# A change to a kernel

A Trainium2 kernel in Tile. Each change is traced through the code before it is run; then its result is given, and at the end why.

## The inputs

From the reference program:

~~~python
D_MODEL = 1024
BATCH = 1
SEQ = 1024
DEPTH = 2
N_EVEN = (DEPTH + 1) // 2
N_ODD = DEPTH // 2
LRU_WIDTH = D_MODEL // 2
LRU_HEADS = 8
LRU_HEAD_DIM = LRU_WIDTH // LRU_HEADS
LRU_CONV = 4
LRU_C = 8.0
LRU_MIN_RAD = 0.9
LRU_MAX_RAD = 0.999
SC_WIDTH = D_MODEL // 2
SC_CONV = 3
EVEN_IN = 2 * LRU_WIDTH + 3 * SC_WIDTH
SGU_WIDTH = D_MODEL // 2
SGU_HEADS = 8
SGU_HEAD_DIM = SGU_WIDTH // SGU_HEADS
CHUNK = 128
FOX_HEADS = 8
FOX_HEAD_DIM = 64
FOX_WIDTH = FOX_HEADS * FOX_HEAD_DIM
Q_BLOCK = 128
ODD_IN = 2 * SGU_WIDTH + 3 * FOX_WIDTH + FOX_HEADS
D_FF = 2816
FFN_CONV = 3
EPS = 1e-6
kernel_name = "hybrid_rglru_shortconv_sgu_fox_block"
_drawn_inputs = setup_inputs
def setup_inputs(seed: int = 0) -> dict:
    key = jax.random.key(seed)
    ks = jax.random.split(key, 32)
    f32 = jnp.float32
    def dense(k, shape, fan_in):
        return jax.random.normal(k, shape, f32) * fan_in ** -0.5
    def gain(k, shape):
        return 1.0 + 0.05 * jax.random.normal(k, shape, f32)
    def bias(k, shape):
        return 0.1 * jax.random.normal(k, shape, f32)
    a_c = jax.random.uniform(ks[9], (N_EVEN, LRU_WIDTH), f32, LRU_MIN_RAD, LRU_MAX_RAD)
    s_base = a_c ** (1.0 / LRU_C)
    lru_lambda = jnp.log(s_base) - jnp.log1p(-s_base)
    return {
        "x": jax.random.normal(ks[0], (BATCH, SEQ, D_MODEL), f32),
        "mix0_norm": gain(ks[1], (N_EVEN, D_MODEL)),
        "mix0_w_in": dense(ks[2], (N_EVEN, D_MODEL, EVEN_IN), D_MODEL),
        "lru_conv_w": dense(ks[3], (N_EVEN, LRU_CONV, LRU_WIDTH), LRU_CONV),
        "lru_conv_b": bias(ks[4], (N_EVEN, LRU_WIDTH)),
        "lru_wa": dense(ks[5], (N_EVEN, LRU_HEADS, LRU_HEAD_DIM, LRU_HEAD_DIM), LRU_HEAD_DIM),
        "lru_ba": bias(ks[6], (N_EVEN, LRU_WIDTH)),
        "lru_wx": dense(ks[7], (N_EVEN, LRU_HEADS, LRU_HEAD_DIM, LRU_HEAD_DIM), LRU_HEAD_DIM),
        "lru_bx": bias(ks[8], (N_EVEN, LRU_WIDTH)),
        "lru_lambda": lru_lambda,
        "sconv_w": dense(ks[10], (N_EVEN, SC_CONV, SC_WIDTH), SC_CONV),
        "sconv_b": bias(ks[11], (N_EVEN, SC_WIDTH)),
        "mix0_w_out": dense(ks[12], (N_EVEN, LRU_WIDTH + SC_WIDTH, D_MODEL), LRU_WIDTH + SC_WIDTH),
        "mix1_norm": gain(ks[13], (N_ODD, D_MODEL)),
        "mix1_w_in": dense(ks[14], (N_ODD, D_MODEL, ODD_IN), D_MODEL),
        "sgu_norm": gain(ks[15], (N_ODD, SGU_WIDTH)),
        "sgu_w": dense(ks[16], (N_ODD, SGU_HEADS, CHUNK, CHUNK), CHUNK),
        "sgu_b": 1.0 + bias(ks[17], (N_ODD, SGU_HEADS, CHUNK)),
        "fox_bf": bias(ks[18], (N_ODD, FOX_HEADS)),
        "mix1_w_out": dense(ks[19], (N_ODD, SGU_WIDTH + FOX_WIDTH, D_MODEL), SGU_WIDTH + FOX_WIDTH),
        "ffn_norm": gain(ks[20], (DEPTH, D_MODEL)),
        "ffn_up": dense(ks[21], (DEPTH, D_MODEL, 2 * D_FF), D_MODEL),
        "ffn_conv_w": dense(ks[22], (DEPTH, FFN_CONV, 2 * D_FF), FFN_CONV),
        "ffn_conv_b": bias(ks[23], (DEPTH, 2 * D_FF)),
        "ffn_down": dense(ks[24], (DEPTH, D_FF, D_MODEL), D_FF),
        "final_norm": gain(ks[25], (D_MODEL,)),
    }
def setup_inputs(seed=0):
    import zlib
    import numpy as np
    out = dict(_drawn_inputs(seed))
    spreads = {}
    factors = {'lru_ba': 6.802, 'lru_bx': 4.326, 'sgu_norm': 5.299, 'fox_bf': 4.769}
    for name, (base, spread) in spreads.items():
        noise = np.random.default_rng([zlib.crc32(name.encode()), seed]).standard_normal(out[name].shape)
        drawn = base * np.exp(spread * noise) if base else spread * noise
        out[name] = __import__('jax').numpy.asarray(drawn.astype(out[name].dtype))
    for name, factor in factors.items():
        out[name] = (out[name] * factor).astype(out[name].dtype)
    return out
~~~

## The kernel

This version passes the check below. Parts that the changes do not touch are left out, as marked.

~~~python
from contextlib import ExitStack, nullcontext
import concourse.bass as bass
import concourse.tile as tile
from concourse import mybir
from concourse.masks import make_identity
from concourse._compat import with_exitstack
F32 = mybir.dt.float32
F32R = mybir.dt.float32r
AF = mybir.ActivationFunctionType
ALU = mybir.AluOpType
AX = mybir.AxisListType
PSUM = bass.MemoryType.PSUM
DRAM = bass.MemoryType.DRAM
P = 128
T = 1024
H = 512
D = 1024
DC = 8
NH = 8
HD = 64
DFF = 2816
NF = DFF // P
EPS = 1e-6
LEAD = 16
TICK = 5
BANKS = {"S": 2, "pf": 3, "pt": 2, "acc": 1}
LAG = 2
EARLY = 3
NTH = 3
NWST = 2
MARKS = [LEAD, 49, 84, 122, 163, 200, 243, 263, 300]
LRU_C = 8.0
GROUPS = {0: [(0, 8), (8, 6), (14, 8)], 1: [(0, 8), (8, 6), (14, 4), (18, 4)]}
HALF = (slice(0, H), slice(H, T))
START = [(a[0], int(a[1])) for a in "r0 r1 s0 r2 s1 p0 r3 s2 p1 s3 p2 w0 p3".split()]
A_STEPS = ((), (0,), (1,), (2,), (3,), (4,), (5,), (6, 7))
def run(*gens):
    for g in gens:
        for _ in g:
            pass
def weave(main, fill, pace, done=0, stop=None):
    for pos in main:
        want = pace(pos)
        while done < want and fill is not None:
            if next(fill, "end") == "end":
                fill = None
            done += 1
        if stop is not None and pos >= stop:
            break
    if fill is not None:
        run(fill)
class Weights:
    def __init__(self, nc, pool, plan):
        self.nc, self.pool, self.plan = nc, pool, plan
        self.eng = nc.vector
        self.more = None
        self.raw, self.ready = [], {}
        self.n_dma = self.n_conv = self.n_get = self.n_take = 0
        self.n_ring = 0
    def _dma(self):
        n = NWST + (self.more is not None)
        while self.n_dma < min(self.n_conv + n, len(self.plan)):
            key, ap = self.plan[self.n_dma]
            k, m = ap.shape[1], ap.shape[2]
            if self.more is not None and self.n_dma % 3 == 2:
                w = self.more.tile([P, DC, P], F32, tag="wst2", name=f"wst{self.n_dma}")
            else:
                w = self.pool.tile([P, DC, P], F32, tag="wst", bufs=NWST, name=f"wst{self.n_dma}")
            self.nc.sync.dma_start(w[:, :k, :m], ap)
            self.raw.append((w, k, m))
            self.n_dma += 1
    def pair(self):
        n = self.n_ring
        self.n_ring += 1
        if self.more is not None and n % 5 > 2:
            return [self.more.tile([P, DC, P], F32R, tag=t, bufs=2, name=f"{t}x{n}")
                    for t in ("wh2", "wl2")]
        return [self.pool.tile([P, DC, P], F32R, tag=t, bufs=3, name=f"{t}{n}")
                for t in ("wh", "wl")]
    def ahead(self, depth=3, eng=None):
        self._dma()
        while self.n_conv < min(self.n_get + depth, len(self.plan)):
# ... lines 83 to 85 left out
            wh, wl = self.pair()
            self.nc.scalar.copy(wh[:, :k, :m], w[:, :k, :m])
            (eng or self.eng).tensor_tensor(
                wl[:, :k, :m], w[:, :k, :m], wh[:, :k, :m].bitcast(F32), op=ALU.subtract)
# ... lines 90 to 93 left out
    def get(self, key, depth=3):
        assert self.plan[self.n_get][0] == key, (self.plan[self.n_get][0], key)
        self.ahead(depth)
        r = self.ready.pop(self.n_get)
        self.n_get += 1
        return r
    def take(self, key):
        assert self.plan[self.n_take][0] == key + "*", (self.plan[self.n_take][0], key)
        self._dma()
        self.n_take += 1
        return self.raw[self.n_take - 1][0]
    def done(self):
        self.n_conv += 1
        self.n_get += 1
        self._dma()
@with_exitstack
def trunk(ctx: ExitStack, tc: tile.TileContext, x, mix0_norm, mix0_w_in, lru_conv_w, lru_conv_b,
# ... lines 111 to 117 left out
    def win(w, c0):
        return w[0, :, c0:c0 + P].rearrange("(k p) m -> p k m", p=P)
# ... lines 120 to 133 left out
        def dn(h, f0, n):
            for oc in range(DC):
                plan.append((f"{ly}d{h}{f0}{oc}",
                             ffn_down[ly, f0 * P:(f0 + n) * P, oc * P:(oc + 1) * P]
                             .rearrange("(k p) m -> p k m", p=P)))
# ... lines 139 to 151 left out
        def p_sgu(c):
            plan.append((f"1g{c}", win(mix1_w_in, 512 + c * P)))
            plan.append((f"1u{c}", win(mix1_w_in, c * P)))
        def p_qkv(c):
            for i, nm in enumerate("qkv"):
                plan.append((f"1{nm}{c}", win(mix1_w_in, 1024 + 512 * i + c * P)))
# ... lines 158 to 167 left out
    cp = ctx.enter_context(tc.tile_pool(name="const", bufs=1))
    wpool = ctx.enter_context(tc.tile_pool(name="wp", bufs=1))
    tmp = ctx.enter_context(tc.tile_pool(name="tmp", bufs=1))
    dram = ctx.enter_context(tc.tile_pool(name="dr", bufs=1, space=DRAM))
    W = Weights(nc, wpool, plan)
    def t4(name):
        return tmp.tile([P, T], F32, tag="t4", bufs=4, name=name)
    def t2(name):
        return tmp.tile([P, H], F32, tag="t2", bufs=4, name=name)
    def pbig(name):
        return psum["big"].tile([P, T], F32, tag="big", name=name)
    psum = {}
    def open_psum(name):
        psum["one"] = None
        psum["cms"] = [tc.tile_pool(name=f"{t}{name}", bufs=n, space=PSUM)
                       for t, n in (("big", 2), ("sml", 4))]
        psum["big"], psum["sml"] = [cm.__enter__() for cm in psum["cms"]]
    def close_psum():
        for cm in psum["cms"][::-1]:
            cm.__exit__(None, None, None)
    open_psum("a")
    def psml(name):
        if psum["one"]:
            return psum["one"](name)
        return psum["sml"].tile([P, H], F32, tag="sml", name=name)
    eps = cp.tile([P, 1], F32, name="eps")
    dve.memset(eps, EPS)
    junk = cp.tile([P, 1], F32, name="junk")
    act.activation(junk, eps, AF.Abs_reciprocal_sqrt)
    ident = cp.tile([P, P], F32, name="ident")
    make_identity(nc, ident)
    ones = cp.tile([P, P], F32, name="ones")
    pool.memset(ones, 1.0 / D)
    def load_rows(name, groups):
        n = sum(r for _, r in groups)
        raw = t2(f"raw_{name}")[:, :P]
        at, offs = 0, []
        for ap, r in groups:
            nc.sync.dma_start(raw[at:at + r, :], ap)
            offs.append(at)
            at += r
        t = cp.tile([P, n], F32, name=f"par_{name}")
        return t, offs, raw, n
    def turn_rows(t, offs, raw, n):
        ps = psml("pt")
        pe.transpose(ps[:, :n], raw[:n, :], ident[:n, :n])
        dve.tensor_copy(t, ps[:, :n])
        return t
    def r1(ap):
        return ap.rearrange("a (c p) -> (a c) p", p=P)
    AH = cp.tile([P, DC, T], F32R, name="AH")
    AL = cp.tile([P, DC, T], F32R, name="AL")
    st = {"hT": None, "pool": None}
    def open_h(name):
        st["pool"] = tc.tile_pool(name=f"h_{name}", bufs=1, side="right")
        p = st["pool"].__enter__()
        st["hT"] = p.tile([P, DC, T], F32, name=f"hT_{name}")
    def close_h():
        st["pool"].__exit__(None, None, None)
        st["hT"] = None
    hdr = dram.tile([P, DC, T], F32, name="hdr")
    class Norm:
        def __init__(self, half, gcol, name, put=False):
            self.h, self.gcol, self.name = half, gcol, f"{name}{half}"
            self.put = put
            self.hT = st["hT"]
            self.ss = None
        def sq(self, c):
            s = HALF[self.h]
            t = self.ss = (t2(f"ss_{self.name}") if c == 0 else self.ss)
            if c == 0:
                act.activation(t, self.hT[:, c, s], AF.Square)
            else:
                q = t2(f"sq_{self.name}{c}")
                act.activation(q, self.hT[:, c, s], AF.Square)
                dve.tensor_tensor(t, t, q, op=ALU.add)
        def rstd(self):
            ps = psml(f"ms_{self.name}")
            pe.matmul(ps, ones, self.ss, start=True, stop=True)
            r0, q = t2(f"r0_{self.name}"), t2(f"q_{self.name}")
            act.activation(r0, ps, AF.Abs_reciprocal_sqrt, bias=eps)
            dve.scalar_tensor_tensor(q, ps, EPS, r0, op0=ALU.add, op1=ALU.mult)
            dve.scalar_tensor_tensor(q, q, -0.5, r0, op0=ALU.mult, op1=ALU.mult)
            dve.scalar_tensor_tensor(r0, q, 1.5, r0, op0=ALU.add, op1=ALU.mult)
            self.r = r0
        def chunk(self, c, eng=None):
            s = HALF[self.h]
            y = self.hT[:, c, s] if self.put else t2(f"y_{self.name}{c}")
            dve.scalar_tensor_tensor(y, self.hT[:, c, s], self.gcol(c), self.r,
                                     op0=ALU.mult, op1=ALU.mult)
            split(AH[:, c, s], AL[:, c, s], y, eng or (pool if c % 2 else dve))
        def rest(self):
            self.rstd()
            for c in range(DC):
                self.chunk(c, dve)
    def rsqrt_set():
        act.activation(junk, eps, AF.Abs_reciprocal_sqrt)
    def split(h, l, src, eng=None):
        return (act.copy(h, src),
                (eng or dve).tensor_tensor(l, src, h.bitcast(F32), op=ALU.subtract))
    def proj_half(ps, w, s, hook=None):
        wh, wl = w
        for k in range(DC):
            for i, (a, b) in enumerate(((wh, AH), (wh, AL), (wl, AH))):
                pe.matmul(ps, a[:, k], b[:, k, s], start=(k == 0 and i == 0),
                          stop=(k == DC - 1 and i == 2))
            if k == 3 and hook is not None:
                hook()
    def proj(key):
        w = W.get(key)
        ps = pbig(key)
        for s in HALF:
            proj_half(ps[:, s], w, s)
        return ps
    def proj_two(k1, k2, hook=None, between=None):
        w1, w2 = W.get(k1), W.get(k2)
        p1, p2 = pbig(k1), pbig(k2)
        for h, s in enumerate(HALF):
            for p_, w in ((p1, w1), (p2, w2)):
                proj_half(p_[:, s], w, s, hook)
                hook = None
            if h == 0 and between is not None:
                between()
        return p1, p2
    def conv(dst, src, taps, bias):
        n = len(taps)
        act.activation(dst, src, AF.Identity, scale=taps[n - 1], bias=bias)
        for j in range(n - 2, -1, -1):
            dl = n - 1 - j
            dve.scalar_tensor_tensor(dst[:, dl:], src[:, :T - dl], taps[j], dst[:, dl:],
                                     op0=ALU.mult, op1=ALU.add)
    def cols(t, off, n=1):
        return lambda c: t[:, off + c:off + c + 1]
    order = [s for s in ("mix0", "ffn0", "mix1", "ffn1") if s in stages] + ["fin"]
    sp_cm = tc.tile_pool(name="start", bufs=1)
    spl = sp_cm.__enter__()
    g0 = spl.tile([P, D], F32, name="g0")
    xs_, last = [], {}
    class Start:
        def __init__(self, half):
            self.h = half
            self.ss = spl.tile([P, 4, 4], F32, name=f"sss{half}")
        def load(self, tt):
            xt = spl.tile([P, D], F32, tag="x", bufs=5, name=f"x{tt}")
            nc.sync.dma_start(xt, x[tt * P:(tt + 1) * P, :])
            xs_.append(xt)
        def root(self, tt):
            y = t4(f"xn{tt}")
            sm = self.ss[:, tt % 4]
            v, r, q = sm[:, 1:2], sm[:, 2:3], sm[:, 3:4]
            act.activation(y, xs_[tt], AF.Square, accum_out=sm[:, 0:1])
            dve.tensor_scalar(v, sm[:, 0:1], 1.0 / D, EPS, op0=ALU.mult, op1=ALU.add)
            act.activation(r, v, AF.Abs_reciprocal_sqrt)
            dve.tensor_tensor(q, v, r, op=ALU.mult)
            dve.scalar_tensor_tensor(q, q, -0.5, r, op0=ALU.mult, op1=ALU.mult)
            dve.scalar_tensor_tensor(r, q, 1.5, r, op0=ALU.add, op1=ALU.mult)
            return y, r
        def scale(self, tt, y, r):
            dve.scalar_tensor_tensor(y, xs_[tt], r, g0, op0=ALU.mult, op1=ALU.mult)
        def put(self, tt, y):
            for q_ in range(2):
                ps = psml(f"xp{tt}{q_}")
                for i in range(4):
                    c = 4 * q_ + i
                    pe.transpose(ps[:, i * P:(i + 1) * P], y[:, c * P:(c + 1) * P], ident)
                src = ps.rearrange("p (i t) -> p i t", i=4)
                dst = slice(4 * q_, 4 * q_ + 4), slice(tt * P, (tt + 1) * P)
                last["act"] = act.copy(AH[:, dst[0], dst[1]], src)
                last["dve"] = dve.tensor_tensor(
                    AL[:, dst[0], dst[1]], src, AH[:, dst[0], dst[1]].bitcast(F32),
                    op=ALU.subtract)
        def rest(self):
            t0 = 4 * self.h
            if self.h == 0:
                warm = psml("warm")
                for _ in range(12):
                    pe.matmul(warm[:, :P], ident, ident, start=True, stop=True)
            ys = {}
            for op, i in START:
                if op == "r":
                    ys[i] = self.root(t0 + i)
                elif op == "s":
                    self.scale(t0 + i, *ys[i])
                elif op == "p":
                    self.put(t0 + i, ys[i][0])
                elif self.h == 0:
                    W.ahead(1, pool)
            if self.h == 1:
                turn_rows(*par_rows)
                sp_cm.__exit__(None, None, None)
    norm = [Start(0), Start(1)]
    for tt in range(4):
        norm[0].load(tt)
        if tt == 0:
            nc.sync.dma_start(g0, mix0_norm.partition_broadcast(P))
    W._dma()
    par_rows = load_rows("a", [
# ... lines 365 to 373 left out
    for tt in range(4, 8):
        norm[0].load(tt)
    norm[0].rest()
    class Out:
        def __init__(self, ly):
            self.ly = ly
            open_h(f"o{ly}")
            self.hT = st["hT"]
            if ly:
                for s in HALF:
                    for c in range(DC):
                        nc.sync.dma_start(self.hT[:, c, s], hdr[:, c, s])
            g = gcols[order[order.index(f"mix{ly}") + 1]]
            self.norms = [Norm(h, g, f"no{ly}", put=True) for h in range(2)]
        def residual(self, oc):
            xc = t4(f"xc{oc}").rearrange("p (n c) -> p n c", n=DC)
            nc.sync.dma_start(xc, x[:, oc * P:(oc + 1) * P].rearrange("(n p) c -> p n c", p=P))
            for h in range(2):
                ps = psml(f"xr{oc}{h}")
                for i in range(4):
                    pe.transpose(ps[:, i * P:(i + 1) * P], xc[:, 4 * h + i], ident)
                act.copy(self.hT[:, oc, HALF[h]], ps)
        def evict(self, ps, h, oc):
            s, hT = HALF[h], self.hT
            if h == 1 and oc == 0:
                self.norms[0].rstd()
            dve.tensor_tensor(hT[:, oc, s], ps, hT[:, oc, s], op=ALU.add)
            nc.sync.dma_start(hdr[:, oc, s], hT[:, oc, s])
            self.norms[h].sq(oc)
            for c in A_STEPS[oc] if h else ():
                self.norms[0].chunk(c)
        def block(self, h, oc):
            ps = psml(f"op{self.ly}{h}{oc}")
            proj_half(ps, W.get(f"{self.ly}o{h}{oc}"), HALF[h])
            return ps
    def out_proj0(y_rest):
# ... lines 410 to 412 left out
        for oc in range(DC):
            w = W.get(f"0o0{oc}")
            if oc < DC - 1:
                o_.residual(oc + 1)
            ps = psml(f"op00{oc}")
            proj_half(ps, w, HALF[0])
            if oc == 0:
# ... lines 420 to 424 left out
        for oc in range(DC):
            o_.evict(o_.block(1, oc), 1, oc)
        return o_.norms
    cw = {}
    def load_cw(ly):
        w = [ffn_conv_w[ly, k].rearrange("(c p) -> c p", p=P) for k in range(3)]
        b = ffn_conv_b[ly].rearrange("(c p) -> c p", p=P)
        rows = (load_rows(f"c{ly}0", [(w[0], 44), (w[1], 44)]),
                load_rows(f"c{ly}1", [(w[2], 44), (b, 44)]))
        def turn():
            cw[ly] = [turn_rows(*r) for r in rows]
        return turn
    hid = [dram.tile([P, NF, T], F32, name=f"hid{i}") for i in range(2)]
    def ffn(ly, norms):
        after = order[order.index(f"ffn{ly}") + 1]
        taps = [cols(cw[ly][0], 0), cols(cw[ly][0], 44), cols(cw[ly][1], 0)]
        bias = cols(cw[ly][1], 44)
        fp = tc.tile_pool(name=f"ffn{ly}", bufs=1)
        pl = fp.__enter__()
        TH = pl.tile([P, 3, 4, H], F32R, name=f"TH{ly}")
        TL = pl.tile([P, 3, 4, H], F32R, name=f"TL{ly}")
        fd_cm = tc.tile_pool(name=f"fd{ly}", bufs=1)
        fd = fd_cm.__enter__()
        A0, A1 = HALF
        Y = {"11": [t[:, 0:4, A0] for t in (AH, AL)], "21": [t[:, 4:8, A0] for t in (AH, AL)],
# ... lines 450 to 454 left out
        def prep_a(f):
            w = ws[f] = {"g": W.take(f"{ly}g{f}"), "v": W.take(f"{ly}v{f}"), "a": W.pair()}
            split(*w["a"], w["g"])
        def prep_s(f, n):
            w = ws[f]
            g, v = w["g"], w["v"]
            if n == 0:
                s1 = w["s1"] = (t2(f"s1{ly}{f}") if w2[0] is None else
                                w2[0].tile([P, H], F32, tag="s1", bufs=2, name=f"s1{ly}{f}")
                                ).rearrange("p (k m) -> p k m", k=4)
                dve.tensor_tensor(s1, v[:, 0:4], v[:, 4:8], op=ALU.add)
                dve.tensor_tensor(v[:, 0:4], g[:, 0:4], v[:, 0:4], op=ALU.subtract)
            else:
                dve.tensor_tensor(g[:, 0:4], w["s1"], g[:, 0:4], op=ALU.subtract)
                dve.tensor_tensor(g[:, 4:8], g[:, 4:8], g[:, 0:4], op=ALU.subtract)
        def prep_b(f):
            w = ws[f]
            w["b"] = W.pair()
            low = split(*w["b"], w["g"])[1]
            W.done()
            return low
        def prep_c(f):
            w = ws[f]
            w["c"] = W.pair()
            split(*w["c"], w["v"])
            W.done()
        def prep_d(f):
            w = ws[f]
            w["d"] = [fd.tile([P, 4, P], F32R, tag=t, name=f"{t}{ly}{f}") for t in ("dh", "dl")]
            split(*w["d"], w["s1"])
        def prod(ps, x, k0, y, first=True):
            (xh, xl), (yh, yl) = x, Y[y]
            for k in range(4):
                for i, (a, b) in enumerate(((xh, yh), (xh, yl), (xl, yh))):
                    last = pe.matmul(ps, a[:, k0 + k], b[:, k],
                                     start=(first and k == 0 and i == 0),
                                     stop=(k == 3 and i == 2), skip_group_check=True)
            return last
        def t4x(name):
            return w2[0].tile([P, T], F32, tag="t4x", bufs=2, name=name)
        class Tail:
            def __init__(self, f, g, v):
                self.f, self.g, self.v = f, g, v
            def ident(self):
                f, new = self.f, t4x if w2[0] is not None else t4
                self.cg, self.cv = new(f"cg{ly}{f}"), new(f"cv{ly}{f}")
                act.activation(self.cg, self.g, AF.Identity, scale=taps[2](f), bias=bias(f))
                act.activation(self.cv, self.v, AF.Identity, scale=taps[2](NF + f),
                               bias=bias(NF + f))
            def tap(self, dst, src, c, j):
                dl = 2 - j
                dve.scalar_tensor_tensor(dst[:, dl:], src[:, :T - dl], taps[j](c), dst[:, dl:],
                                         op0=ALU.mult, op1=ALU.add)
            def conv_g(self):
                for j in (1, 0):
                    self.tap(self.cg, self.g, self.f, j)
            def silu(self):
                act.activation(self.cg, self.cg, AF.Silu)
            def conv_v(self, j):
                self.tap(self.cv, self.v, NF + self.f, j)
            def end(self):
                dve.tensor_tensor(self.cv, self.cv, self.cg, op=ALU.mult)
                nc.sync.dma_start(hid[ly][:, self.f], self.cv)
            def rest(self):
                self.conv_g()
                self.silu()
                self.conv_v(1)
                self.conv_v(0)
                self.end()
            def whole(self):
                self.ident()
                self.rest()
        p0 = proj_two(f"{ly}g0", f"{ly}v0", norms[1].rest)
        prep_a(1)
        prep_s(1, 0)
        prep_s(1, 1)
        y11, y21, y12, y22 = (st["hT"][:, a, s] for s in HALF
                              for a in (slice(0, 4), slice(4, 8)))
        tt2 = [t4(f"T2{i}{ly}").rearrange("p (k t) -> p k t", k=2) for i in range(2)]
        ks = slice(0, 2), slice(2, 4)
        dve.tensor_tensor(y11, y12, y11, op=ALU.subtract)
        for k, t in zip(ks, tt2):
            dve.tensor_tensor(t, y22[:, k], y11[:, k], op=ALU.subtract)
            t2h, t2l = split(TH[:, 0, k], TL[:, 0, k], t)
        prep_b(1)
        first = [t4(f"{n}0{ly}") for n in "gv"]
        act.copy(first[0], p0[0])
        prep_d(1)
        def tokens(p1):
            with tc.issue_after(t2h.ins), tc.issue_after(t2l.ins):
                _, t1l = split(*Y["1"], y11)
                dve.tensor_tensor(y12[:, ks[0]], y22[:, ks[0]], y12[:, ks[0]], op=ALU.subtract)
            with tc.issue_after(p1.ins), tc.issue_after(t1l.ins):
                dve.tensor_tensor(y12[:, ks[1]], y22[:, ks[1]], y12[:, ks[1]], op=ALU.subtract)
                split(TH[:, 1, ks[0]], TL[:, 1, ks[0]], y12[:, ks[0]])
                prep_c(1)
                split(TH[:, 1, ks[1]], TL[:, 1, ks[1]], y12[:, ks[1]])
                act.copy(first[1], p0[1])
                for k, t in zip(ks, tt2):
                    dve.tensor_tensor(y21[:, k], y21[:, k], t, op=ALU.subtract)
                    _, t4l = split(TH[:, 2, k], TL[:, 2, k], y21[:, k])
            close_h()
            w2_cm = tc.tile_pool(name=f"w2{ly}", bufs=1)
            W.more = w2[0] = w2_cm.__enter__()
            return w2_cm, t4l
        prev = Tail(0, *first)
        slots = [(AH[:, c], AL[:, c]) for c in range(DC)]
        th6, tl6 = (t.rearrange("p a b t -> p (a b t)").rearrange("p (s t) -> p s t", t=T)
                    for t in (TH, TL))
        slots += [(th6[:, c], tl6[:, c]) for c in range(6)]
        def stage(f, slot):
            r = t4(f"hr{ly}{f}")
            nc.sync.dma_start(r, hid[ly][:, f])
            split(*slots[slot], r)
        w = ws[1]
        X, R, YZ = psml(f"X{ly}1"), psml(f"R{ly}1"), pbig(f"YZ{ly}1")
        y_, z_ = YZ[:, HALF[0]], YZ[:, HALF[1]]
        g, v = t4(f"g{ly}1"), t4(f"v{ly}1")
        prod(X, w["a"], 0, "11")
        p1 = t2(f"p1{ly}1")
        w2_cm, t4l = tokens(act.copy(p1, X))
        with tc.issue_after(t4l.ins):
            prep_a(2)
        prod(y_, w["a"], 4, "21")
        dve.tensor_tensor(g[:, HALF[0]], y_, p1, op=ALU.add)
        prod(R, w["b"], 4, "22")
        prod(X, w["b"], 0, "2", False)
        u2 = t2(f"u2{ly}1")
        act.copy(u2, X)
        m5 = prod(z_, w["d"], 0, "1")
        prep_s(2, 0)
        with tc.issue_after(m5.ins):
            prod(X, w["c"], 0, "3", False)
        u3 = t2(f"u3{ly}1")
        act.copy(u3, X)
        prep_s(2, 1)
        prep_d(2)
        dve.tensor_tensor(v[:, HALF[1]], z_, u3, op=ALU.add)
        dve.tensor_tensor(u2, z_, u2, op=ALU.add)
        dve.tensor_tensor(g[:, HALF[1]], R, u2, op=ALU.add)
        b2l = prep_b(2)
        p4 = prod(X, w["c"], 4, "4", False)
        act.copy(v[:, HALF[0]], X)
        with tc.issue_after(b2l.ins):
            prep_c(2)
            prev.whole()
        prev = Tail(1, g, v)
        prev.ident()
        for f in range(2, NF):
            w, nxt = ws.pop(f), f + 1 if f + 1 < NF else None
            X = psml(f"X{ly}{f}")
            YZ = pbig(f"YZ{ly}{f}")
            y_, z_ = YZ[:, HALF[0]], YZ[:, HALF[1]]
            g, v = t4(f"g{ly}{f}"), t4(f"v{ly}{f}")
            with tc.issue_after(p4.ins) if f == 2 else nullcontext():
                prod(X, w["a"], 0, "11")
            p1 = t2(f"p1{ly}{f}")
            act.copy(p1, X)
            if nxt:
                prep_a(nxt)
            prev.conv_g()
            prod(y_, w["a"], 4, "21")
            prev.silu()
            dve.tensor_tensor(g[:, HALF[0]], y_, p1, op=ALU.add)
            prev.conv_v(1)
            prod(X, w["b"], 0, "2", False)
            u2 = t2(f"u2{ly}{f}")
            act.copy(u2, X)
            prev.conv_v(0)
            prev.end()
            prod(z_, w["d"], 0, "1")
            p5 = t2(f"p5{ly}{f}")
            act.copy(p5, z_)
            if nxt:
                prep_s(nxt, 0)
            prod(X, w["c"], 0, "3", False)
            u3 = t2(f"u3{ly}{f}")
            act.copy(u3, X)
            if nxt:
                prep_s(nxt, 1)
                prep_d(nxt)
            else:
                for c in range(4):
                    stage(c, c)
            dve.tensor_tensor(v[:, HALF[1]], p5, u3, op=ALU.add)
            prod(z_, w["b"], 4, "22", False)
            dve.tensor_tensor(g[:, HALF[1]], z_, u2, op=ALU.add)
            if nxt:
                prep_b(nxt)
            prod(X, w["c"], 4, "4", False)
            act.copy(v[:, HALF[0]], X)
            if nxt:
                prep_c(nxt)
# ... lines 648 to 650 left out
        for c in range(4, 8):
            stage(c, c)
        prev.rest()
        W.more = w2[0] = None
        w2_cm.__exit__(None, None, None)
        fd_cm.__exit__(None, None, None)
        open_h(f"f{ly}")
# ... lines 658 to 660 left out
        def down(h, tag, f0, a, oc):
            wh, wl = W.get(f"{ly}d{tag}{f0}{oc}")
            for s in (HALF if h is None else (HALF[h],)):
                ps = psml(f"dp{ly}{f0}{oc}{s.start}")
                n = len(a)
                for k in range(n):
                    ah, al = a[k]
                    for i, (p_, q_) in enumerate(((wh, ah), (wh, al), (wl, ah))):
                        pe.matmul(ps, p_[:, k], q_[:, s], start=(k == 0 and i == 0),
                                  stop=(k == n - 1 and i == 2))
                dve.tensor_tensor(hT[:, oc, s], ps, hT[:, oc, s], op=ALU.add)
        def finish(f0, a):
# ... lines 673 to 679 left out
            fin_cm = tc.tile_pool(name="fin", bufs=1)
            pl = fin_cm.__enter__()
            gf = pl.tile([P, D], F32, name="gf")
            nc.sync.dma_start(gf, final_norm.rearrange("(a d) -> a d", a=1).partition_broadcast(P))
            rsqrt_set()
            def residual(tt):
                r = t4(f"res{tt}")
                for q in range(2):
                    ps = psml(f"rt{tt}{q}")
                    for i in range(4):
                        pe.transpose(ps[:, i * P:(i + 1) * P],
                                     hT[:, 4 * q + i, tt * P:(tt + 1) * P], ident)
                    act.copy(r[:, HALF[q]], ps)
                return r
            def part(ps, tt, k0, k1):
                ts_ = slice(tt * P, (tt + 1) * P)
                for s in HALF:
                    for k in range(k0, k1):
                        (ah, al), (wh, wl) = a[k], ws[k]
                        for i, (p_, q_) in enumerate(((ah, wh), (al, wh), (ah, wl))):
                            pe.matmul(ps[:, s], p_[:, ts_], q_[:, s], start=(k == 0 and i == 0),
                                      stop=(k == n - 1 and i == 2), skip_group_check=True)
            def out_tile(tt, ps, r):
                o_ = t4(f"o{tt}")
                sm = pl.tile([P, 4], F32, tag="fsm", bufs=3, name=f"fsm{tt}")
# ... lines 705 to 716 left out
            res = [residual(0), residual(1)]
            ps = [pbig("f0"), pbig("f1")]
            for tt in range(2):
                part(ps[tt], tt, 0, n - 1)
            for tt in range(DC):
                if tt >= 2:
                    ps.append(pbig(f"f{tt}"))
                    part(ps[tt], tt, 0, n - 1)
                part(ps[tt], tt, n - 1, n)
# ... lines 726 to 760 left out
    def mix0(norms):
        pxa, pga = proj_two("0xa0", "0ga0", between=norms[1].rest)
        yp = tc.tile_pool(name="y0", bufs=1)
        ypl = yp.__enter__()
        Y = ypl.tile([P, DC, T], F32, name="Y0")
        lp = tc.tile_pool(name="l0", bufs=1)
        pl = lp.__enter__()
        small = pl.tile([P, 40], F32, name="lsm")
# ... lines 769 to 791 left out
        for nm, wsrc in (("a", lru_wa), ("x", lru_wx)):
# ... lines 793 to 798 left out
            h_ = pl.tile([P, 4, P], F32R, name=f"gwh{nm}")
            l_ = pl.tile([P, 4, P], F32R, name=f"gwl{nm}")
            with tc.issue_after(last["act"].ins), tc.issue_after(last["dve"].ins):
                split(h_, l_, raw)
            gw.append((h_, l_))
        def lt(name, bufs=1, dt=F32):
            return pl.tile([P, T], dt, tag=name[:-1], bufs=bufs, name=name)
        def gate(name, w, c, xh, xl):
            out_ = []
            for hh, s in enumerate(HALF):
                ps = psml(f"{name}{hh}")
                for i, (a, b) in enumerate(((w[0], xh), (w[0], xl), (w[1], xh))):
                    pe.matmul(ps, a[:, c], b[:, s], start=i == 0, stop=i == 2)
                out_.append((ps, s))
            return out_
# ... lines 814 to 817 left out
        def y_put(c, h):
            split(AH[:, c, HALF[h]], AL[:, c, HALF[h]], Y[:, c, HALF[h]])
        for c in range(4):
# ... lines 821 to 831 left out
            cpr = t4(f"cpr{c}")
            act.copy(cpr, pcp)
            pra = gate(f"ra{c}", gw[0], c, xh, xl)
            pix = gate(f"ix{c}", gw[1], c, xh, xl)
# ... lines 836 to 865 left out
        lp.__exit__(None, None, None)
        r = out_proj0(lambda: [y_put(c, 1) for c in range(DC)])
        yp.__exit__(None, None, None)
        return r
    def mix1(norms):
        close_h()
        close_psum()
        ps_cm = tc.tile_pool(name="ps1", bufs=1, space=PSUM)
        psp = ps_cm.__enter__()
        keep_cm, rest_cm = (tc.tile_pool(name=n, bufs=1) for n in ("l1k", "l1r"))
        keep, rest = keep_cm.__enter__(), rest_cm.__enter__()
        lo, hi = slice(0, HD), slice(HD, P)
        def bank(tag, name):
            return psp.tile([P, H], F32, tag=tag, bufs=BANKS[tag], name=name)
        def pfill(name):
            return bank("pf", name)
        def ptask(name):
            return bank("pf", name)
        psum["one"] = pfill
        pend = []
        def after(n, fn):
            pend.append([n, fn])
        def tick():
            due = []
            for t in pend:
                t[0] -= 1
                if t[0] == 0:
                    due.append(t)
            for t in due:
                pend.remove(t)
                t[1]()
# ... lines 897 to 912 left out
        fraw = rest.tile([P, DC, NH], F32, name="fraw")
        pool.dma_start(fraw, mix1_w_in[0, :, 2560:2568].rearrange("(k p) m -> p k m", p=P))
        fst = rest.tile([P, DC, 16], F32R, name="fst")
        split(fst[:, :, 0:8], fst[:, :, 8:16], fraw)
        bf = rest.tile([8, 1], F32, name="bf")
        pool.dma_start(bf, fox_bf.rearrange("a h -> h a"))
        sel = rest.tile([16, 8], F32, name="sel")
        dve.tensor_tensor(sel, ident[0:16, 0:8], ident[0:16, 8:16], op=ALU.add)
        cdr = dram.tile([NH, T], F32, name="cdr")
        ydr = dram.tile([P, DC, T], F32, name="ydr")
# ... lines 923 to 925 left out
        def f_half(hh):
            pf = pfill(f"f{hh}")
            for k in range(DC):
                for i, b in enumerate((AH, AL)):
                    pe.matmul(pf[0:16], fst[:, k], b[:, k, HALF[hh]], start=(k == 0 and i == 0),
                              stop=(k == DC - 1 and i == 1))
            rows = t2(f"frow{hh}")
            act.copy(rows[0:16], pf[0:16])
            f_rows.append(rows)
        def f_end():
            for hh, s in enumerate(HALF):
                pg = bank("acc", f"fl{hh}")
                pe.matmul(pg[0:8], sel, f_rows[hh][0:16], start=True, stop=True)
                dve.tensor_scalar(lx[0:8, s], pg[0:8], bf, None, op0=ALU.add)
            act.activation(cr[0:8], lx[0:8], AF.Abs)
            act.activation(cr[0:8], cr[0:8], AF.Sigmoid)
            act.activation(cr[0:8], cr[0:8], AF.Ln)
            dve.scalar_tensor_tensor(lx[0:8], lx[0:8], 0.0, cr[0:8], op0=ALU.min, op1=ALU.add)
            dve.tensor_tensor_scan(cr[0:8], on8[0:8], lx[0:8], 0.0, op0=ALU.mult, op1=ALU.add)
            nc.sync.dma_start(cdr, cr[0:8])
        stk, cbs = {}, {}
        def load_c(h_):
            cbs[h_] = (keep if h_ % 2 else rest).tile([P, T], F32, tag="cb", name=f"cb{h_}")
            nc.sync.dma_start(cbs[h_], cdr[h_:h_ + 1, :].partition_broadcast(P))
        def qkv(pr, first=False):
            e, o_ = 2 * pr, 2 * pr + 1
            sides = ((e, lo, hi), (o_, hi, lo))
            def stack(tag, h_, shape):
                if (tag, h_) not in stk:
                    p_, n_ = (keep, 1) if h_ % 4 == 3 else (rest, 3 if tag == "qs" else 2)
                    stk[tag, h_] = p_.tile(shape, F32R, tag=tag, bufs=n_, name=f"{tag}{h_}")
                return stk[tag, h_]
            def tail_q(ps, s, hh):
                for h_, r, nr in sides:
                    q = stack("qs", h_, [P, T])
                    act.activation(q[r, s], ps[r], AF.Copy, scale=-(HD ** -0.5))
                    dve.scalar_tensor_tensor(q[nr, s], ps[r], -(HD ** -0.5),
                                             q[r, s].bitcast(F32), op0=ALU.mult, op1=ALU.subtract)
            def tail_k(ps, s, hh):
                for h_, r, nr in sides:
                    k_, l_ = stack("kh", h_, [P, T]), stack("kl", h_, [P, T])
                    act.copy(k_[r, s], ps[r])
                    dve.tensor_tensor(l_[r, s], ps[r], k_[r, s].bitcast(F32), op=ALU.subtract)
                    pool.tensor_copy(k_[nr, s], k_[r, s].bitcast(F32))
                    nc.sync.dma_start(l_[nr, s].bitcast(F32), l_[r, s].bitcast(F32))
            def tail_v(ps, s, hh):
                v = t2(f"v{pr}{hh}")
                act.copy(v, ps)
                def turn():
                    pt = ptask(f"vt{pr}{hh}")
                    for i in range(4):
                        pe.transpose(pt[:, i * P:(i + 1) * P], v[:, i * P:(i + 1) * P], ident)
                    pv = pt.rearrange("p (n c) -> p n c", n=4)
                    for h_, r, _ in sides:
                        vv = stack("vv", h_, [P, DC, P])[:, 4 * hh:4 * hh + 4]
                        act.copy(vv[:, :, lo], pv[:, :, r])
                        dve.tensor_tensor(vv[:, :, hi], pv[:, :, r], vv[:, :, lo].bitcast(F32),
                                          op=ALU.subtract)
                after(1, turn)
            tails = {"q": tail_q, "k": tail_k, "v": tail_v}
            if first:
                ws = {nm: W.get(f"1{nm}{pr}") for nm in "qkv"}
                for nm in "qkv":
                    yield from half(f"1{nm}{pr}", ws[nm], 0, tails[nm],
                                    norms[1].rest if nm == "q" else None)
                for nm in "qkv":
                    yield from half(f"1{nm}{pr}", ws[nm], 1, tails[nm])
# ... lines 993 to 1003 left out
        def attn(h_):
# ... lines 1005 to 1009 left out
            def soft(j):
                n = (j + 1) * P
                q_ = slice(j * P, n)
                S = []
# ... lines 1014 to 1019 left out
                cm = keep.tile([P, P], F32, tag="cm", bufs=2, name=f"cm{h_}{j}")
                pool.affine_select(cm, cb[:, q_], [[-1, P]], ALU.is_ge, 1e30, base=0,
                                   channel_multiplier=1)
                sm = keep.tile([P, 8], F32, tag="sm", bufs=4, name=f"sm{h_}{j}")
# ... lines 1024 to 1037 left out
            def pv(g):
                j0, j1 = pts[2 * g], pts[2 * g + 1]
                acc = []
                def mm(m, th, tl):
                    if not acc:
                        acc.append(bank("acc", f"acc{h_}{g}"))
                    for i in range(2):
                        kb = 2 * m + i
                        c0 = P if kb == 2 * g + 1 else 0
                        for z, t in enumerate((th, tl)):
                            pe.matmul(acc[0][:, c0:256], stk["vv", h_][:, kb],
                                      t[:, 256 * i:256 * i + 256 - c0],
                                      start=(kb == 0 and z == 0),
                                      stop=(kb == 2 * g + 1 and z == 1), skip_group_check=True)
                todo = []
                for m in range(g + 1):
# ... lines 1054 to 1060 left out
                    th = keep.tile([P, H], F32R, tag="th", bufs=NTH, name=f"th{h_}{g}{m}")
                    tl = keep.tile([P, H], F32R, tag="tl", bufs=NTH, name=f"tl{h_}{g}{m}")
                    act.copy(th[:, :a], pt[:, :a])
                    dve.tensor_tensor(tl[:, :a], pt[:, :a], th[:, :a].bitcast(F32),
                                      op=ALU.subtract)
                    todo.append((m, th, tl))
                    if len(todo) == LAG:
                        mm(*todo.pop(0))
                    yield
                while todo:
                    mm(*todo.pop(0))
                    if todo:
                        yield
                yt = keep.tile([P, 256], F32, tag="yt", bufs=2, name=f"yt{h_}{g}")
                act.copy(yt[lo], acc[0][hi, :256])
                if h_ == NH - 1:
                    at = rows, 7, slice(256 * g, 256 * g + 256)
# ... lines 1078 to 1084 left out
        def chain(heads):
            prev = None
            for h_ in heads:
                soft, pv = attn(h_)
                n = 0
                for step in steps(soft, pv, prev, h_):
                    n += 1
                    yield h_ + min(n / 22, 0.999)
                prev = pv
            for _ in prev(3):
                n += 1
                yield h_ + min(n / 22, 0.999)
# ... lines 1097 to 1111 left out
        mhalf = rest.tile([P, 8], F32, name="mhalf")
        pool.memset(mhalf, -0.5)
        def sgu(c):
            raw = t2(f"sw{c}")[:, :256].rearrange("p (e s) -> p e s", e=2)
            nc.sync.dma_start(raw, sgu_w[0, 2 * c:2 * c + 2].rearrange("e t s -> t e s"))
            gain = rest.tile([P, P], F32, tag="gain", name=f"gain{c}")
# ... lines 1118 to 1120 left out
            wth = rest.tile([P, 2, P], F32R, tag="wth", name=f"wth{c}")
            wtl = rest.tile([P, 2, P], F32R, tag="wtl", name=f"wtl{c}")
            us = []
            def turn_w():
                pw = ptask(f"pw{c}")
                for e in range(2):
                    pe.transpose(pw[:, e * P:(e + 1) * P], raw[:, e], ident)
                pw_ = pw[:, :256].rearrange("p (e s) -> p e s", e=2)
                split(wth, wtl, pw_)
            def tail_g(ps, s, hh):
                gz = t2(f"gz{c}{hh}")
                act.activation(gz, ps, AF.Gelu_apprx_tanh)
                after(1, lambda: norm_g(gz, s, hh))
            def norm_g(gz, s, hh):
                pt = ptask(f"gt{c}{hh}")
# ... lines 1136 to 1139 left out
                sm = rest.tile([P, 4, 8], F32, tag="gsm", bufs=2, name=f"gsm{c}{hh}")
# ... lines 1141 to 1152 left out
                gvh = rest.tile([P, H], F32R, tag="gvh", name=f"gvh{c}{hh}")
                gvl = rest.tile([P, H], F32R, tag="gvl", name=f"gvl{c}{hh}")
                split(gvh, gvl, sq)
                after(1, lambda: mix(hh, gvh, gvl, g3))
            def mix(hh, gvh, gvl, sg):
                gh, gl = (t.rearrange("p (n d) -> p n d", n=4) for t in (gvh, gvl))
                pm = ptask(f"pm{c}{hh}").rearrange("p (e n d) -> p e n d", e=2, n=4)
                for e in range(2):
                    d_ = slice(e * HD, (e + 1) * HD)
                    for i, (a, b) in enumerate(((wth, gh), (wth, gl), (wtl, gh))):
                        pe.matmul(pm[:, e], a[:, e], b[:, :, d_], start=i == 0, stop=i == 2)
                    act.activation(sg[:, :, d_], pm[:, e], AF.Identity,
                                   bias=par[:, o_gb + 2 * c + e:o_gb + 2 * c + e + 1])
                after(1, lambda: gate(hh, sg))
            def tail_u(ps, s, hh):
                u = t2(f"u{c}{hh}")
                act.activation(u, ps, AF.Gelu_apprx_tanh)
                us.append(u)
            def gate(hh, sg):
                pt = ptask(f"mt{c}{hh}")
                for i in range(4):
                    pe.transpose(pt[:, i * P:(i + 1) * P], sg[:, i], ident)
                dve.tensor_tensor(us[hh], pt, us[hh], op=ALU.mult)
                if c == 3:
                    split(AH[:, 3, HALF[hh]], AL[:, 3, HALF[hh]], us[hh])
                else:
                    nc.sync.dma_start(ydr[:, c, HALF[hh]], us[hh])
# ... lines 1180 to 1184 left out
        def fill():
            for pr in range(4):
                yield from sgu(pr)
                if pr < 3:
                    yield from qkv(pr + 1)
            while pend:
                tick()
                yield
        run(qkv(0, first=True))
        filler = fill()
        for _ in range(LEAD):
            next(filler)
        heads = chain(range(NH))
        weave(heads, filler,
              lambda pos: MARKS[int(pos)] + (pos % 1) * (MARKS[int(pos) + 1] - MARKS[int(pos)]),
              LEAD, stop=7 + 13 / 22)
        rest_cm.__exit__(None, None, None)
        def y_half(h):
            s = HALF[h]
            for c in (0, 1, 2, 4, 5, 6, 7):
                r = lo if c == 7 else slice(0, P)
                y = t2(f"yr{h}{c}")
                nc.sync.dma_start(y[r], ydr[r, c, s])
                split(AH[r, c, s], AL[r, c, s], y[r])
        y_half(0)
        o_ = Out(1)
        def part(ps, w, ks):
            for k in ks:
                for i, (a, b) in enumerate(((w[0], AH), (w[0], AL), (w[1], AH))):
                    pe.matmul(ps, a[:, k], b[:, k, HALF[0]], start=(k == 0 and i == 0),
                              stop=(k == DC - 1 and i == 2))
                yield
        def blocks():
# ... lines 1218 to 1223 left out
            for oc in range(EARLY):
                ps, w = early.pop(0)
                yield from part(ps, w, (DC - 1,))
                o_.evict(ps, 0, oc)
# ... lines 1228 to 1232 left out
        def share(pos):
            n_[0] += 1
            return 2.4 * n_[0]
# ... lines 1236 to 1241 left out
        for oc in range(DC):
# ... lines 1243 to 1245 left out
            o_.evict(ps, 1, oc)
        return o_.norms
    for s_ in order[:-1]:
        if s_ == "mix0":
# ... lines 1250 to 1256 left out
_INS = ['x', 'mix0_norm', 'mix0_w_in', 'lru_conv_w', 'lru_conv_b', 'lru_wa', 'lru_ba', 'lru_wx',
# ... lines 1258 to 1260 left out
_OUTS = [((1, 1024, 1024), 'float32')]
def kernel(**inputs):
# ... lines 1263 to 1269 left out
    for name in _INS:
        a = _np.ascontiguousarray(inputs[name])
        arrays[f"in_{name}_dram"] = a
        args.append(nc.dram_tensor(f"in_{name}_dram", a.shape, _mybir.dt.from_np(a.dtype), kind="ExternalInput").ap())
    for i, (shape, dtype) in enumerate(_OUTS):
        dt = _mybir.dt.from_np(_np.dtype(dtype))
        args.append(nc.dram_tensor(f"out_{i}_dram", shape, dt, kind="ExternalOutput").ap())
    with _tile.TileContext(nc) as tc:
        trunk(tc, *args)
    r = _run(nc, [arrays], core_ids=[0])
# ... lines 1280 to 1282 left out
~~~

## The check

Each version is built for the chip and then run in the instruction-level simulator with its race detector on. The run must end, and the outputs must be finite and agree with the reference within bounds. A version can fail by a data race, a semaphore race, a deadlock, NaN or inf, wrong values, a read of memory that it has not written, or a refusal by the build. The simulator fills memory that was never written with NaN and refuses most reads of bytes that still belong to an earlier tile. Tile gives a tile its slot at its first write; tiles of one tag take their slots in the order in which the code first writes them, while other ready work may be reordered; a deadlock over slots is found when the kernel is built.

## Change 1, to the kernel above

~~~diff
--- before.py
+++ after.py
@@ -524,7 +524,7 @@
             def whole(self):
                 self.ident()
                 self.rest()
-        p0 = proj_two(f"{ly}g0", f"{ly}v0", norms[1].rest)
+        p0 = list(proj_two(f"{ly}g0", f"{ly}v0", norms[1].rest))
         prep_a(1)
         prep_s(1, 0)
         prep_s(1, 1)
@@ -538,9 +538,9 @@
             t2h, t2l = split(TH[:, 0, k], TL[:, 0, k], t)
         prep_b(1)
         first = [t4(f"{n}0{ly}") for n in "gv"]
-        act.copy(first[0], p0[0])
+        act.copy(first[0], p0.pop(0))
         prep_d(1)
-        def tokens(p1):
+        def tokens(p1, add_g):
             with tc.issue_after(t2h.ins), tc.issue_after(t2l.ins):
                 _, t1l = split(*Y["1"], y11)
                 dve.tensor_tensor(y12[:, ks[0]], y22[:, ks[0]], y12[:, ks[0]], op=ALU.subtract)
@@ -549,7 +549,9 @@
                 split(TH[:, 1, ks[0]], TL[:, 1, ks[0]], y12[:, ks[0]])
                 prep_c(1)
                 split(TH[:, 1, ks[1]], TL[:, 1, ks[1]], y12[:, ks[1]])
-                act.copy(first[1], p0[1])
+                act.copy(first[1], p0.pop())
+                after_g = add_g()
+            with tc.issue_after(after_g.ins):
                 for k, t in zip(ks, tt2):
                     dve.tensor_tensor(y21[:, k], y21[:, k], t, op=ALU.subtract)
                     _, t4l = split(TH[:, 2, k], TL[:, 2, k], y21[:, k])
@@ -567,16 +569,15 @@
             nc.sync.dma_start(r, hid[ly][:, f])
             split(*slots[slot], r)
         w = ws[1]
-        X, R, YZ = psml(f"X{ly}1"), psml(f"R{ly}1"), pbig(f"YZ{ly}1")
-        y_, z_ = YZ[:, HALF[0]], YZ[:, HALF[1]]
+        X, R, y_, z_ = (psml(f"{n}{ly}1") for n in ("X", "R", "y", "z"))
         g, v = t4(f"g{ly}1"), t4(f"v{ly}1")
         prod(X, w["a"], 0, "11")
         p1 = t2(f"p1{ly}1")
-        w2_cm, t4l = tokens(act.copy(p1, X))
+        copied = act.copy(p1, X)
+        prod(y_, w["a"], 4, "21")
+        w2_cm, t4l = tokens(copied, lambda: dve.tensor_tensor(g[:, HALF[0]], y_, p1, op=ALU.add))
         with tc.issue_after(t4l.ins):
             prep_a(2)
-        prod(y_, w["a"], 4, "21")
-        dve.tensor_tensor(g[:, HALF[0]], y_, p1, op=ALU.add)
         prod(R, w["b"], 4, "22")
         prod(X, w["b"], 0, "2", False)
         u2 = t2(f"u2{ly}1")
~~~

### Trace

1. The diff, hunk by hunk.
   - `p0` becomes a list of the two `big` PSUM tiles g0 and v0.
   - `first[0]` is copied from `p0.pop(0)`; `tokens` gains the parameter `add_g`.
   - In `tokens`, `first[1]` is copied from `p0.pop()`. `after_g = add_g()` then runs, and the `y21` loop moves under `issue_after(after_g.ins)`.
   - `X, R, y_, z_` become four `sml` tiles of [P, H]; the two-bank `YZ` of f = 1 is gone.
   - `prod(y_, w["a"], 4, "21")` moves ahead of `tokens`. The add into `g[:, HALF[0]]` (tag `t4`) moves inside it as a lambda.

2. Pops. `p0 = [g0, v0]`. `pop(0)` returns g0 and leaves [v0], and `pop()` returns v0. Each tile reaches the same copy as before, and `tokens` is called once. The lambda runs before the loop rebinds `g`, `y_` or `p1`, so its names are those of f = 1. The values agree.

3. PSUM space. Pool `big` has 2 tiles of 4 KiB (4 banks) and `sml` 4 tiles of 2 KiB (4 banks), 8 in all. Each `prod` writes 512 fp32 columns, one full bank, which is the limit the Trainium skill's PSUM page gives. First writes run X1, y1, R1, z1: four slots. Could a fifth be wanted too soon? The next is `X{ly}2` at f = 2, and y1's only reader is the add into `g[:, HALF[0]]`, issued earlier. The `sml` ring has no cycle of its own.

4. Accumulation flags. y, R and z each start with `start=True` at k = 0, i = 0, now in separate banks. X starts with "11" and continues with `first=False` for "2", "3" and "4", with no other group in its bank. By the PSUM page a first matmul clears written-bits across its whole bank, so separate banks keep the groups apart.

5. Operands of the moved product. `prod(y_, w["a"], 4, "21")` reads `AH[:, 4:8, A0]` and its AL twin, per the printed `Y["21"]`, and pair a of f = 1 written by `prep_a(1)`. The printed writes in `tokens` go to `Y["1"]`, `TH[:, 1]`, `TH[:, 2]`, hT and a weight pair. The definition of `Y["1"]` is in a left-out line. The former code read "21" after that write, so an overlap would already have replaced the operand there. PE order stays X, y, R, X.

6. The add itself: `dve.tensor_tensor(g[:, HALF[0]], y_, p1, op=ALU.add)` takes one PSUM input and one SBUF input, which VectorE allows. `p1` is written by `copied`, and `y_` by the product just before. The operands are sound. What remains is where `g` gets its memory.

7. Tag `t4`: `tmp.tile([P, T], F32, tag="t4", bufs=4, name=name)`. The first writes in this stretch, in code order:
   - 1: `T20`, by `dve.tensor_tensor(t, y22[:, k], y11[:, k], ...)` at k = 0:2.
   - 2: `T21`, the same at k = 2:4.
   - 3: `first[0]`, by `act.copy(first[0], p0.pop(0))`.
   - 4: `first[1]`, by `act.copy(first[1], p0.pop())` in `tokens`.
   - 5: `g` of f = 1, by the add, now directly after number 4.
   - 6: `v` of f = 1, later.
   A fifth tile needs one of the four slots back. Which of them can be released before the add?

8. T20 and T21. Their last readers are `dve.tensor_tensor(y21[:, k], y21[:, k], t, op=ALU.subtract)` for `t` in `tt2`. In the old order both subtractions preceded the first write of `g`, so `g` could take T20's slot. In the new order the loop follows the add and sits under `with tc.issue_after(after_g.ins):`. `after_g` is a VectorE instruction and so are the subtractions, so each receives an edge behind the add. Neither slot can return before the add runs.

9. `first[0]` and `first[1]`. Their readers are `Tail(0, *first)`: `ident` on ScalarE, and `conv_g` and `conv_v` on VectorE. They are traced by `prev.whole()` under `issue_after(b2l.ins)`. The edge binds only VectorE, so the ScalarE `ident` may run early. The taps `self.tap(self.cg, self.g, ...)` and `self.tap(self.cv, self.v, ...)` also read `first`, and they are VectorE work behind `b2l`.

10. Can `b2l` run before the add? `prep_a(2)` is traced under `issue_after(t4l.ins)`, so its VectorE subtraction, which reads the raw tile `w["g"]`, follows `t4l`. `t4l` is the last low split of the `y21` loop, itself behind `after_g`. `prep_s(2, 1)` overwrites `g[:, 0:4]` of that raw tile after the subtraction's read, and `prep_b(2)` splits the result to make `b2l`. The chain is add, `y21` loop, `t4l`, `prep_a(2)`, `prep_s(2, 1)`, `b2l`, taps. Both `first` tiles stay held until the add has run.

11. The cycle: the add needs a `t4` slot, and all four holders (T20, T21, `first[0]`, `first[1]`) are released only by instructions ordered after the add. Could `first[1]` be written later than `g`, leaving one slot? Tiles of one tag are first written in code order, so it comes ahead of `g`. Even if it did not, it would need a slot of its own before its readers could run. No other `t4` tile between them offers a slot: the Tail uses `t4x`, and `hr` tiles come at the end of `ffn`.

12. Remaining places. Dropping the `copied` edge from the ScalarE half of the `y21` splits is harmless: those copies read `y21` written behind the add, which itself reads `p1`. `YZ{ly}2` at f = 2 finds both `big` slots free once g0 and v0 are copied. `close_h` still follows the last hT accesses. None of these offers a way out of step 11.

13. Weighing: the PSUM rearrangement, flags and operand values hold. The slot cycle on `t4` follows from printed lines, an explicit edge and a ring of four, on every schedule, and it appears in the first `ffn` traced. The forecast is a deadlock over slots, found when the kernel is built, before any value is computed.

Verdict before the run: it deadlocks (chance of passing: 4 in 100).

### Result

The version deadlocked.

~~~text
DeadlockException: Deadlock detected!
Tile g01_2646 (needed by I-2689, InstTensorTensor from kernel.py::578) is waiting for a slot of tag 't4' of pool 'tmp' (bufs=4); all of that tag's slots are held by T200_2620, T210_2621, g00_2635, v00_2636.
Tile wst42_2700 (needed by I-2701, InstDMACopy from kernel.py::69) is waiting for a slot of tag 'wst' of pool 'wp' (bufs=2); all of that tag's slots are held by wst40_2633, wst41_2684.
If the tiles on a line above must be live at the same time, raise bufs= for their tag or give some of them another tag.
  line 1278, in kernel: with _tile.TileContext(nc) as tc:
~~~

## Trying a fix

Steps 7 to 11 found this fault: g01_2646 is the tile of the add at line 578, and T200_2620, T210_2621, g00_2635 and v00_2636 are its four holders. The wst42 line is a consequence, since wst40 and wst41 likely await f = 2 preparation behind t4l. A repair must free T200 before the add.

~~~diff
--- before.py
+++ after.py
@@ -551,9 +551,10 @@
                 split(TH[:, 1, ks[1]], TL[:, 1, ks[1]], y12[:, ks[1]])
                 act.copy(first[1], p0.pop())
+                dve.tensor_tensor(y21[:, ks[0]], y21[:, ks[0]], tt2[0], op=ALU.subtract)
                 after_g = add_g()
             with tc.issue_after(after_g.ins):
-                for k, t in zip(ks, tt2):
-                    dve.tensor_tensor(y21[:, k], y21[:, k], t, op=ALU.subtract)
-                    _, t4l = split(TH[:, 2, k], TL[:, 2, k], y21[:, k])
+                split(TH[:, 2, ks[0]], TL[:, 2, ks[0]], y21[:, ks[0]])
+                dve.tensor_tensor(y21[:, ks[1]], y21[:, ks[1]], tt2[1], op=ALU.subtract)
+                _, t4l = split(TH[:, 2, ks[1]], TL[:, 2, ks[1]], y21[:, ks[1]])
             close_h()
             w2_cm = tc.tile_pool(name=f"w2{ly}", bufs=1)
~~~

The first y21 subtraction is T20's last reader and no longer waits for the add, so T20's slot can pass to g; v can later take T21's. The early product, the four single-bank tiles and the add ahead of the remaining VectorE work all stay. Values are unchanged and t4l is still the last low split. The risk is a second cycle or race hidden by the build stop, perhaps through the left-out Y["1"] or the full sml ring; it weighs little. Chance of passing: 87 in 100.

The patched version passed the check.

The run confirms that letting the first `y21` subtraction precede the add cures the slot cycle for the check; the patched version was not run on a chip. It gives up the add's place ahead of that one subtraction and keeps the rest of the change. "A repair must free T200 before the add" is too strong: T210's slot would also serve, and so would a larger `bufs` or another tag, if SBUF has room. The reason given for the `wst` wait rests on left-out lines.

## Why change 1 failed

A slot of a tag is freed only after the last access to its holder, and a tile takes its slot at its first write, in code order. Before the change both `y21` subtractions, the last readers of T20 and T21, were traced ahead of the first write of `g` and carried no edge behind it, so a slot came back in time. The edge `issue_after(after_g.ins)` took that away.

On a chip. The build stops while the instructions are being ordered, so no program exists and nothing reaches a chip.

The trace in hindsight. The forecast was right. Steps 7 to 11 decided it: the count of five first writes against four slots, then the edges behind the add. Step 5's list of the printed writes in `tokens` leaves out the `TL` tiles, `first[1]`, `g` and the raw weight tile that `W.done()` loads in `prep_c(1)`; the moved product reads none of them. The "even if" of step 11 carries no weight: had `g` taken the fourth slot before `first[1]`, the add could have run and T20 and T21 been released, so the code order of first writes decides. In step 5 `Y["21"]` is printed but the definition of `Y["1"]` is in a left-out line, and the message does not touch either. The early product of step 5 and the bank split of steps 3 and 4 stay in the patched version, which passed with them, in the simulator. The `wst` wait was not foreseen. No second fault showed.

To carry over. When an ordering edge or a data dependency puts the last accesses to a ring's tiles behind an instruction that first writes another tile of that ring, count the holders against `bufs`. If the holders fill the ring and the release of every one lies behind that write, the build deadlocks.
